# A change to a kernel

A Trainium2 kernel in raw Bass. Each change is traced through the code before it is run; then its result is given, and at the end why.

## The inputs

From the reference program:

~~~python
D_MODEL = 2048
BATCH = 1
SEQ = 128
DEPTH = 1
DEC_BATCH = 1
DEC_SEQ = 512
PAST_LEN = 256
GRID_W = 64
N_HEADS = 16
N_KV_HEADS = 4
HEAD_DIM = 128
Q_GROUP = N_HEADS // N_KV_HEADS
ATTN_WIDTH = N_HEADS * HEAD_DIM
KV_WIDTH = N_KV_HEADS * HEAD_DIM
WINDOW = 128
BLOCK = 128
CONV_WIDTH = D_MODEL // 2
CONV_KERNEL = 31
N_EXPERTS = 16
D_EXPERT = D_MODEL // 2
EC_FACTOR = 2
ROPE_BASE = 10000.0
EPS = 1e-6
N_MOD = 6
NEG = -1e30
SPLITS = (2 * CONV_WIDTH,
          2 * CONV_WIDTH + ATTN_WIDTH,
          2 * CONV_WIDTH + ATTN_WIDTH + KV_WIDTH,
          2 * CONV_WIDTH + ATTN_WIDTH + 2 * KV_WIDTH,
          2 * CONV_WIDTH + ATTN_WIDTH + 2 * KV_WIDTH + D_MODEL)
IN_COLS = 2 * CONV_WIDTH + ATTN_WIDTH + 2 * KV_WIDTH + 2 * D_MODEL
kernel_name = "hybrid_diffusion_conformer_swa_ec_step"
_drawn_inputs = setup_inputs
def setup_inputs(seed: int = 0) -> dict:
    key = jax.random.key(seed)
    ks = jax.random.split(key, 32)
    f32 = jnp.float32
    nrm = lambda k, shp, s: jax.random.normal(k, shp, f32) * s
    D = D_MODEL
    return {
        "x_prompt": nrm(ks[0], (BATCH, SEQ, D), 1.0),
        "x_sample": nrm(ks[1], (DEC_BATCH, DEC_SEQ, D), 1.0),
        "c": nrm(ks[2], (DEC_BATCH, D), 1.0),
        "cache_k": nrm(ks[3], (DEC_BATCH, DEPTH, PAST_LEN, N_KV_HEADS, HEAD_DIM), 1.0),
        "cache_v": nrm(ks[4], (DEC_BATCH, DEPTH, PAST_LEN, N_KV_HEADS, HEAD_DIM), 1.0),
        "c_ctx": nrm(ks[5], (D,), 1.0),
        "w_ada": nrm(ks[6], (DEPTH, D, N_MOD * D), 0.5 * D ** -0.5),
        "b_ada": nrm(ks[7], (DEPTH, N_MOD * D), 0.01),
        "norm1_g": 1.0 + nrm(ks[8], (DEPTH, D), 0.01),
        "w_in": nrm(ks[9], (DEPTH, D, IN_COLS), D ** -0.5),
        "conv_dw": nrm(ks[10], (DEPTH, CONV_KERNEL, CONV_WIDTH), CONV_KERNEL ** -0.5),
        "conv_dw_b": nrm(ks[11], (DEPTH, CONV_WIDTH), 0.01),
        "conv_ln_g": 1.0 + nrm(ks[12], (DEPTH, CONV_WIDTH), 0.01),
        "conv_ln_b": nrm(ks[13], (DEPTH, CONV_WIDTH), 0.01),
        "w_conv_out": nrm(ks[14], (DEPTH, CONV_WIDTH, D), CONV_WIDTH ** -0.5),
        "attn_sink": nrm(ks[15], (DEPTH, N_HEADS), 0.5),
        "w_attn_out": nrm(ks[16], (DEPTH, ATTN_WIDTH, D), ATTN_WIDTH ** -0.5),
        "w_out": nrm(ks[17], (DEPTH, D, D), D ** -0.5),
        "norm2_g": 1.0 + nrm(ks[18], (DEPTH, D), 0.01),
        "w_router": nrm(ks[19], (DEPTH, D, N_EXPERTS), D ** -0.5),
        "b_router": nrm(ks[20], (DEPTH, N_EXPERTS), 0.01),
        "w_exp_gate": nrm(ks[21], (DEPTH, N_EXPERTS, D, D_EXPERT), D ** -0.5),
        "w_exp_up": nrm(ks[22], (DEPTH, N_EXPERTS, D, D_EXPERT), D ** -0.5),
        "w_exp_down": nrm(ks[23], (DEPTH, N_EXPERTS, D_EXPERT, D), D_EXPERT ** -0.5),
        "final_norm_g": 1.0 + nrm(ks[24], (D,), 0.01),
    }
def setup_inputs(seed=0):
    import zlib
    import numpy as np
    out = dict(_drawn_inputs(seed))
    spreads = {}
    factors = {'cache_k': 6.151,
     'cache_v': 5.115,
     'b_ada': 4.327,
     'norm1_g': 5.971,
     'conv_dw_b': 8.0,
     'conv_ln_g': 8.0,
     'conv_ln_b': 8.0,
     'attn_sink': 8.0,
     'norm2_g': 8.0,
     'b_router': 8.0,
     'final_norm_g': 5.661}
    for name, (base, spread) in spreads.items():
        noise = np.random.default_rng([zlib.crc32(name.encode()), seed]).standard_normal(out[name].shape)
        drawn = base * np.exp(spread * noise) if base else spread * noise
        out[name] = __import__('jax').numpy.asarray(drawn.astype(out[name].dtype))
    for name, factor in factors.items():
        out[name] = (out[name] * factor).astype(out[name].dtype)
    return out
~~~

## The kernel

This version passes the check below. Parts that the changes do not touch are left out, as marked.

~~~python
import concourse.bass as bass
from concourse import mybir
from concourse.alu_op_type import AluOpType as ALU
F32 = mybir.dt.float32
F32R = mybir.dt.float32r
U32 = mybir.dt.uint32
ACT = mybir.ActivationFunctionType
AX = mybir.AxisListType.X
ds = bass.ds
D = 2048
KT = D // 128
NL = 512
NC = 128
N = NL + NC
PAST = 256
NH, NKV, HD = 16, 4, 128
GROUP = NH // NKV
CW = D // 2
CT = CW // 128
TAPS = 31
PAD = TAPS // 2
NE = 16
FT = (D // 2) // 128
CAPL, CAPC = 2 * NL // NE, 2 * NC // NE
CAP = CAPL + CAPC
EPS = 1e-6
SCALE = HD ** -0.5
NEG = -1e30
HALF = N // 2
ZW = PAD + NL + 2 * PAD + NC + PAD
CO = ZW - 2 * PAD
UNIT = 2048
RAW, SPL = 4, 2
A1, QN, GN, SN, TN, CN, ON = 2 * KT, 24, 16, 32, 16, 8, 16
ADA = 6 * KT
U = 4
US = 8
G_Q = A1
G_G = G_Q + QN
G_S = G_G + GN
G_T = G_S + 3 * SN
G_C = G_T + TN
G_O = G_C + CN
G_E = G_O + ON
CREDIT = SPL
CONDW = 62
SLOTS = CAP
PIECES = 2 * KT + 2 * FT
EU = PIECES // 2
ERING = 12
LEAD = ERING - 2
AHEAD = 3
ROW = D + 16
TURNS = 6
def ada_use(j):
    return raw_use(j if j < 2 else j + 2, 0, 1, 0, 0)
def ada_of(j):
    return j // 2 + (KT if j % 2 else 0)
def raw_use(first, stride, body, i, k):
    at = first + stride * k
    return at % RAW, at // RAW + i * (body * stride // RAW)
def build(nc, a, out):
    def sem(name):
        return nc.alloc_semaphore(name)
# ... lines 65 to 68 left out
    Y0 = S0 + 2 * SPL * UNIT * 4
    Z0 = 229344
    names = {}
    def at(name, shape, dtype, offset):
        offset = (offset + 31) // 32 * 32
        names[name] = nc.alloc_sbuf_tensor_at(name, shape, dtype, offset=offset)
        size = 4
        for x in shape[1:]:
            size *= x
        assert offset + size <= Z0, (name, offset + size)
        return names[name], offset + size
# ... lines 80 to 85 left out
    SMALL = o
# ... lines 87 to 96 left out
    ident, o = at("ident", [128, 128], F32, o)
    ones, o = at("ones", [128, 128], F32, o)
# ... lines 99 to 152 left out
    xres, o = at("xres", [128, 3, N], F32, o)
    sq, o = at("sq", [128, N], F32, o)
    ssum, o = at("ssum", [128, N], F32, o)
    xst, o = at("xst", [128, 2, 5, 128], F32, o)
    zst, o = at("zst", [128, 2, 5, 128], F32, o)
    cprod, _ = at("cprod", [128, 2, NE, KT], F32, o - N * 4)
    wrg, o = at("wrg", [128, 2, KT, NE], F32, o)
    wr, o = at("wr", [128, KT, NE], F32, o)
    assert o <= ON0, (o, ON0)
    shslot, o = at("shslot", [SLOTS, D], F32, ON0)
    g2slot, o = at("g2slot", [SLOTS, D], F32, o)
    cst, o = at("cst", [128, 5, NE], F32, o)
    brow, o = at("brow", [128, NE], F32, o)
    csum, o = at("csum", [128, 2, NE], F32, o)
    rstat, o = at("rstat", [128, 4, 5], F32, o)
    assert o <= SMALL - 512, (o, SMALL)
    stage, o = at("stage", [128, 3, 2, KT], F32, ON0 + 6 * N * 4)
    rowsb, o = at("rowsb", [96, 128], F32, o)
    assert o <= ON0 + 2 * D * 4
    lg5, o = at("lg5", [128, 5, NE], F32, Y0)
    sm5b, o = at("sm5b", [128, 5], F32, o)
    rs16, o = at("rs16", [128, 5, 16], F32, o)
    work, o = at("work", [16, N], F32, o)
    vals, o = at("vals", [16, SLOTS], F32, o)
    idxu, o = at("idxu", [16, SLOTS], U32, o)
    idxf, o = at("idxf", [16, SLOTS], F32, o)
    gate_all, o = at("gate_all", [SLOTS, NE], F32, o)
    idx_all, o = at("idx_all", [SLOTS, NE], U32, o)
    xe, o = at("xe", [SLOTS, ROW], F32, o)
# ... lines 182 to 197 left out
    pu = nc.alloc_psum_tensor("pu", [128, 4, 512], F32)
    ps = nc.alloc_psum_tensor("ps", [128, 2, 512], F32)
    pt = nc.alloc_psum_tensor("pt", [128, 2, 512], F32)
    def dr(name, shape):
        return nc.dram_tensor(name, shape, F32).ap()
# ... lines 203 to 220 left out
    const_made, fold_made = sem("const_made"), sem("fold_made")
    cond_ready = sem("cond_ready")
    sq_made, sq_summed = sem("sq_made"), sem("sq_summed")
    norm_mm, norm_t, norm_sq = sem("norm_mm"), sem("norm_t"), sem("norm_sqrt")
    vec_done = sem("vec_done")
    xn_ready = sem("xn_ready")
    h_hi, h_lo = sem("h_hi"), sem("h_lo")
    tabs_loaded = sem("tabs_loaded")
    rope_b, rope_swapped, rope_out, rope_stored = sem("rope_b"), sem("rope_swapped"), sem("rope_out"), sem("rope_stored")
    rope_a = sem("rope_a")
    v_read, v_tr, v_tok, v_stored, vx_stored = sem("v_read"), sem("v_tr"), sem("v_tok"), sem("v_stored"), sem("vx_stored")
    glu_sig, glu_z = sem("glu_sig"), sem("glu_z")
    z_zero = sem("z_zero")
    values_loaded = sem("values_loaded")
    kv_loaded, q_loaded = sem("kv_loaded"), [sem("q_loaded0"), sem("q_loaded1")]
    att_qk, att_nm, att_exp, att_pn = sem("att_qk"), sem("att_nm"), sem("att_exp"), sem("att_pn")
    att_tr, att_pt, att_pv, att_out = sem("att_tr"), sem("att_pt"), sem("att_pv"), sem("att_out")
    att_v = sem("att_v")
    att_stored = [sem("att_stored0"), sem("att_stored1")]
# ... lines 240 to 247 left out
    mix_sum, mix_hi, mix_lo = sem("mix_sum"), sem("mix_hi"), sem("mix_lo")
    x_res = [sem(f"x_res{i}") for i in range(3)]
    res_done, res_sq, res_sum = sem("res_done"), sem("res_sq"), sem("res_sum")
    stage_made, rows_turned, rows_out = sem("stage_made"), sem("rows_turned"), sem("rows_out")
    rows_stored, gscrow_loaded, slots_loaded = sem("rows_stored"), sem("gscrow_loaded"), sem("slots_loaded")
    rt_loaded, wrg_made, cst_sum, cst_mm = sem("rt_loaded"), sem("wrg_made"), sem("cst_sum"), sem("cst_mm")
    post_tr, post_mm, x_turned, z_turned = sem("post_tr"), sem("post_mm"), sem("x_turned"), sem("z_turned")
    acc_stored, z_stored = [sem("acc_stored0"), sem("acc_stored1")], [sem("z_stored0"), sem("z_stored1")]
    sq_mm, rstd_stored = sem("sq_mm"), sem("rstd_stored")
    rt_pe, rt_vec, rt_act = sem("rt_pe"), sem("rt_vec"), sem("rt_act")
    unit_loaded = [sem(f"unit_loaded{i}") for i in range(ERING)]
    ex_hi, ex_lo, ex_mm = sem("ex_hi"), sem("ex_lo"), sem("ex_mm")
    xe_loaded, xe_made = sem("xe_loaded"), sem("xe_made")
    psu_mm, psu_hi, psu_lo = sem("psu_mm"), sem("psu_hi"), sem("psu_lo")
    hid_silu, hid_done = sem("hid_silu"), sem("hid_done")
    y_made, y_free, y_added = sem("y_made"), sem("y_free"), sem("y_added")
    fin_sq, fin_c, fin_root, fin_scaled = sem("fin_sq"), sem("fin_c"), sem("fin_root"), sem("fin_scaled")
    fin_tr, fin_vec, fin_act, fin_stored = sem("fin_tr"), sem("fin_vec"), sem("fin_act"), sem("fin_stored")
    pool_passed, vec_passed = sem("pool_passed"), sem("vec_passed")
    SEGS = [(0, 0, 0, HALF), (HALF, 1, 0, NL - HALF), (NL, 1, NL - HALF, HALF)]
    def att_steps():
        return [(h, j) for h in range(GROUP) for j in range(NL // 128 + 1)]
    STEPS = att_steps()
    NS = len(STEPS)
    CUT = [min(3 * k, NS) for k in range(US + 1)]
    ON_MM = CREDIT + QN + GN + SN + TN + 2 * CN
    def keys_of(j):
        lo, hi = max(0, j - 1), min(NL // 128, j + 2)
        return lo, hi
    def sync_program(sp):
        def load(src, slot, use, first=False):
            if not first:
                sp.wait_ge(raw_freed[slot], 2 * use)
            sp.dma_start(raw[:, slot, :], src).then_inc(raw_loaded[slot], 16)
# ... lines 282 to 305 left out
        def expert_unit(e, j):
            sp.dma_start(ering[:, (j + LEAD) % ERING, :],
                         a["w_experts"][e * EU + j]).then_inc(unit_loaded[(j + LEAD) % ERING], 16)
        for j in range(EU):
            if j < ERING - LEAD:
                sp.wait_ge(raw_freed[j], 2 * (G_E // RAW))
            if j == ERING - LEAD:
                sp.wait_ge(dense_mm, ON_MM + ON)
            if j >= ERING:
                sp.wait_ge(ex_lo, j - ERING + 1)
# ... lines 316 to 324 left out
        for q in range(5):
            for h in range(2):
                sp.wait_ge(fin_vec, 2 * q + h + 1)
                sp.wait_ge(fin_act, 2 * q + h + 1)
                sp.dma_start(out["y"][8 * h:8 * h + 8, :, 128 * q:128 * q + 128].rearrange("k p n -> p k n"),
                             fout[:, q, 8 * h:8 * h + 8, :]).then_inc(fin_stored, 16)
        sp.wait_ge(fin_stored, 16 * 10)
    def pool_program(pool):
        def settle():
            pool.sem_inc(pool_passed, 1)
        pool.memset(ident[:, :], 0.0).then_inc(const_made, 1)
        pool.memset(ones[:, :], 1.0 / D).then_inc(const_made, 1)
        pool.memset(condw[:, :, :], 0.0).then_inc(const_made, 1)
        pool.wait_ge(const_made, 3)
        pool.affine_select(out=ident[:, :], in_=ident[:, :], compare_op=ALU.not_equal, fill=1.0, base=0,
                           pattern=[[-1, 128]], channel_multiplier=1).then_inc(const_made, 1)
        for dst, name in ((bada, "b_ada"), (norms, "norms"), (taps, "taps"), (convp, "convp"),
                          (sinks, "sinks")):
            pool.dma_start(dst[:], a[name]).then_inc(small_loaded, 16)
# ... lines 344 to 347 left out
        def store_v(n):
            pool.wait_ge(v_read, n + 1)
            pool.dma_start(out["v"][n], vst[:, NL:N]).then_inc(vx_stored, 16)
            pool.wait_ge(v_tok, n + 1)
            pool.dma_start(v_d[n], vtk[:, :].rearrange("p (t d) -> p t d", d=HD)).then_inc(v_stored, 16)
        def rotate(n, dst, state=None):
            pool.wait_ge(rope_b, n + 1)
            settle()
            for q in range(4):
                s = q ^ 1
                pool.dma_start(rbs[32 * q:32 * q + 32, :], rb[32 * s:32 * s + 32, :]).then_inc(rope_swapped, 16)
            pool.wait_ge(rope_out, n + 1 + 1)
            settle()
            pool.dma_start(dst, ro[:, :]).then_inc(rope_stored, 16)
            if state is not None:
                pool.dma_start(state, ro[:, NL:N]).then_inc(rope_stored, 16)
# ... lines 364 to 369 left out
        def load_group(i):
            pool.wait_ge(rope_stored, 16 * (2 * NKV + NH))
            pool.wait_ge(v_stored, 16 * NKV)
            load_q(i, 0)
            pool.wait_ge(att_qk, NS * i + 10)
            settle()
            pool.dma_start(ktg[:, 0:N], kT_d[i]).then_inc(kv_loaded, 16)
            pool.dma_start(ktg[:, N:N + PAST], a["cache_k"][i]).then_inc(kv_loaded, 16)
            pool.wait_ge(att_pv, NS * i + 1)
            settle()
            pool.dma_start(vg[:, 0:5, :], v_d[i]).then_inc(values_loaded, 16)
            pool.dma_start(vg[:, 5:7, :], a["cache_v"][i]).then_inc(values_loaded, 16)
        def load_q(i, h):
            pool.wait_ge(att_qk, NS * i + 5 * h + 5)
            settle()
            pool.dma_start(qh[:, h % 2, :], qT_d[i * GROUP + h]).then_inc(q_loaded[h % 2], 16)
# ... lines 386 to 408 left out
        def gate_load(m, which):
            pool.dma_start(gl[:, m % 2, :], th_d[which * KT + m]).then_inc(gl_loaded[m % 2], 16)
# ... lines 411 to 434 left out
        def load_x(t):
            pool.dma_start(xres[:, t % 3, :], a["x"][:, t, :]).then_inc(x_res[t % 3], 16)
        pool.wait_ge(dense_mm, ON_MM)
        for t in range(3):
# ... lines 439 to 450 left out
        for t in range(ON):
            cols = slice(128 * t, 128 * t + 128)
            if t + 3 < ON:
                pool.wait_ge(post_mm, t + 1)
                pool.wait_ge(res_sq, t + 1)
                load_x(t + 3)
# ... lines 457 to 462 left out
        def gather(e):
            pool.indirect_dma_start(xe[:, :], None, z_d[:, :],
                                    bass.IndirectOffsetOnAxis(ap=idx_all[:, e:e + 1], axis=0)).then_inc(xe_loaded, 16)
        def scatter(e):
            pool.indirect_dma_start(acc_d[:, :], bass.IndirectOffsetOnAxis(ap=idx_all[:, e:e + 1], axis=0), ysl[:, :],
                                    None, compute_op=ALU.add).then_inc(y_added, 16)
        for b in range(2):
            pool.wait_ge(z_stored[b], 16 * (ON // 2))
            pool.wait_ge(acc_stored[b], 16 * (ON // 2))
        pool.wait_ge(rstd_stored, 16)
        pool.wait_ge(rt_vec, RV_END)
# ... lines 474 to 485 left out
    RV_RSTD = 7
    RV_LOGITS = 11
    RV_AFF = 14
    RV_TOP = RV_AFF + 3 * (CAPL // 8) - 1 + 3 * (CAPC // 8) - 1 + 2
    RV_END = RV_TOP + 2
    def tensor_program(pe):
        def ada_unit(slot, use, u, bank, read=None):
            pe.wait_ge(raw_loaded[slot], 16 * (use + 1))
            if read is not None:
                pe.wait_ge(mod_ready, read)
            for kt in range(KT):
                g = 32 * (kt % 4)
                last = nc.tensor.matmul(bank[g:g + 32, 0:128], condw[:, kt, 30 - 2 * u:62 - 2 * u],
                                        raw[:, slot, kt * 128:kt * 128 + 128], start=u == 0 and kt < 4,
                                        stop=kt >= KT - 4, skip_group_check=True)
            last.then_inc(raw_freed[slot], 2)
        def row_out(bank, row, read, n):
            pe.wait_ge(ada_read, read)
            nc.tensor.matmul(bank[:, 128:128 + 2 * n], row, fold[:, 0:2 * n], start=True,
                             stop=True).then_inc(ada_turned, 1)
        def dense(d, p, dk, pk, hi, lo, k0, k1, off, kts):
            for kt in range(k0, k1):
                w = off + kt * 128
                for c in range(2):
                    o = pu[:, 2 * pk + c, 0:HALF]
                    cols = slice(c * HALF, c * HALF + HALF)
                    nc.tensor.matmul(o, whi[:, dk, w:w + 128], hi[:, kt, cols], start=kt == 0, stop=False)
                    nc.tensor.matmul(o, whi[:, dk, w:w + 128], lo[:, kt, cols], start=False, stop=False)
                    last = nc.tensor.matmul(o, wlo[:, dk, w:w + 128], hi[:, kt, cols], start=False,
                                            stop=kt == kts - 1)
            if k1 == kts:
                last.then_inc(dense_mm, 1)
        def dense_start(d, p, i=0, body=0):
            pe.wait_ge(hi_ready, d + 1)
            pe.wait_ge(lo_ready, d + 1)
            pe.wait_ge(psum_free[p % 2], i * (body // 2) + (p // 2 + 1))
        def mean_over_channels(src, dst, width, signal):
            for c in range(2):
                last = nc.tensor.matmul(dst[:, c, 0:width], ones[:, :], src[:, c * width:(c + 1) * width],
                                        start=True, stop=True)
            last.then_inc(signal, 1)
# ... lines 527 to 535 left out
        def first_units(kt):
            for d in range(2):
                if kt == 0:
                    dense_start(d, d)
                pe.wait_ge(h_hi, kt + 1)
                pe.wait_ge(h_lo, kt + 1)
                dense(d, d, d, d, hhi, hlo, kt, kt + 1, 0, KT)
# ... lines 543 to 571 left out
        def qk(i, n):
# ... lines 573 to 583 left out
            else:
                nc.tensor.matmul(ps[:, 0, 0:NC], qb, ktg[:, NL:N], start=True, stop=True).then_inc(att_qk, 1)
        def qk_past(i, n):
            h, j = STEPS[n]
            if j < NL // 128:
                pe.wait_ge(att_pt, i * NS + n + 1)
                nc.tensor.matmul(ps[:, 1, 0:PAST], qh[:, h % 2, 128 * j:128 * j + 128], ktg[:, N:N + PAST], start=True,
                                 stop=True).then_inc(att_qk, 1)
        def turn(i, n):
            h, j = STEPS[n]
            lo, hi = keys_of(j)
            blocks = hi - lo + 2 if j < 4 else 1
            pe.wait_ge(att_pn, i * NS + (n + 1))
            pe.wait_ge(att_out, i * NS + n + 1)
            for b in range(blocks):
                last = nc.tensor.transpose(pt[:, 0, 128 * b:128 * b + 128] if b < 4 else ps[:, 1, 0:128],
                                           pn[:, 128 * b:128 * b + 128], ident[:, :])
            last.then_inc(att_tr, 1)
        def pv(i, n):
            h, j = STEPS[n]
            lo, hi = keys_of(j)
            vs = [*range(lo, hi), 5, 6] if j < 4 else [4]
            if n == 0:
                pe.wait_ge(values_loaded, i * 32 + 32)
            pe.wait_ge(att_pt, i * NS + (n + 1) + 1)
            for b, v in enumerate(vs):
                last = nc.tensor.matmul(pt[:, 0, 0:128], vg[:, v, :], pt_sb[:, 128 * b:128 * b + 128],
                                        start=b == 0, stop=b == len(vs) - 1)
            last.then_inc(att_pv, 1)
# ... lines 613 to 618 left out
                def part(k0, k1):
                    dense(d, d, k % 2, k % 2, hhi, hlo, k0, k1, 0, KT)
# ... lines 621 to 647 left out
        D_T = QN + GN + SN
# ... lines 649 to 664 left out
        nc.tensor.transpose(ps[0:96, 0, 0:128], stage[:, :, :, :].rearrange("p r s k -> p (r s k)"),
                            ident[:, :]).then_inc(rows_turned, 1)
        pe.wait_ge(ln_hi, CT)
        pe.wait_ge(ln_lo, CT)
# ... lines 669 to 675 left out
        def post(t):
            pe.wait_ge(res_done, t + 1)
            if t:
                pe.wait_ge(x_turned, t)
                pe.wait_ge(z_turned, t)
            for q in range(5):
                last = nc.tensor.transpose(ps[:, q // 4, 128 * (q % 4):128 * (q % 4) + 128],
                                           xres[:, t % 3, 128 * q:128 * q + 128], ident[:, :])
            last.then_inc(post_tr, 1)
            if t == 0:
                pe.wait_ge(cst_sum, 1)
                nc.tensor.matmul(pt[:, 0, 0:2 * NE], ones[:, :], csum[:, :, :].rearrange("p s e -> p (s e)"),
                                 start=True, stop=True).then_inc(cst_mm, 1)
                pe.wait_ge(wrg_made, 1)
            for q in range(5):
                last = nc.tensor.matmul(pt[:, 1, NE * q:NE * q + NE], xres[:, t % 3, 128 * q:128 * q + 128],
                                        wrg[:, q // 4, t, :], start=t == 0 and q == 0, stop=t == ON - 1,
                                        skip_group_check=True)
            last.then_inc(post_mm, 1)
        for t in range(ON):
            d, p = D_T + TN + CN + t, D_T + TN + 2 * CN + t
            dense_start(d, p)
            dense(d, p, t % 2, t % 2, hhi, hlo, 0, KT, 0, KT)
            if t:
                post(t - 1)
        post(ON - 1)
        pe.wait_ge(res_sum, ON)
        for q in range(5):
            last = nc.tensor.matmul(pt[:, 1, 5 * NE + q:5 * NE + q + 1], ssum[:, 128 * q:128 * q + 128], ones[:, 0:1],
                                    start=False, stop=True, skip_group_check=True)
        last.then_inc(sq_mm, 1)
        pe.wait_ge(x_turned, ON)
        pe.wait_ge(z_turned, ON)
        pe.wait_ge(rt_vec, RV_AFF)
        for q in range(5):
            last = nc.tensor.transpose(ps[0:16, q // 4, 128 * (q % 4):128 * (q % 4) + 128], lg5[:, q, :], ident[:, :])
        last.then_inc(rt_pe, 1)
        pe.wait_ge(rt_vec, RV_TOP)
        nc.tensor.transpose(pt[0:SLOTS, 0, 0:NE], vals[:, :], ident[0:16, 0:16])
        nc.tensor.transpose(pt[0:SLOTS, 0, NE:2 * NE], idxf[:, :], ident[0:16, 0:16]).then_inc(rt_pe, 1)
        def slots_turn(g, made, turn, bank):
            pe.wait_ge(xe_made, made)
            pe.wait_ge(psu_lo, turn + 1)
            for k in range(4):
                c = 128 * (4 * g + k)
                last = nc.tensor.transpose(ps[:, bank, SLOTS * k:SLOTS * k + SLOTS], xe[:, c:c + 128],
                                           ident[0:SLOTS, 0:SLOTS])
            last.then_inc(psu_mm, 1)
        def hid_turn(made, turn, bank):
            pe.wait_ge(hid_done, made)
            pe.wait_ge(psu_lo, turn + 1)
            for k in range(4):
                last = nc.tensor.transpose(ps[:, bank, SLOTS * k:SLOTS * k + SLOTS], hid[:, 128 * k:128 * k + 128],
                                           ident[0:SLOTS, 0:SLOTS])
            last.then_inc(psu_mm, 1)
# ... lines 731 to 771 left out
    def scalar_program(act):
        def split_hi(slot, use, d, dk):
            act.wait_ge(raw_loaded[slot], 16 * (use + 1))
            act.wait_ge(dense_mm, d_done(d))
            nc.scalar.copy(whi[:, dk, :], raw[:, slot, :]).then_inc(hi_ready, 1)
            act.wait_ge(hi_ready, d + 1)
            act.sem_inc(raw_freed[slot], 1)
        def ada_read_out(slot, use, bank, row):
            act.wait_ge(raw_freed[slot], 2 * use + 2)
            nc.scalar.copy(row, bank[:, 0:128]).then_inc(ada_read, 1)
        for freed in (att_exp, att_pt, att_out):
            act.sem_inc(freed, 1)
# ... lines 784 to 792 left out
        def modulated_hi(kt):
            act.wait_ge(xn_ready, kt + 1)
            nc.scalar.copy(hhi[:, kt, :], xin[:, kt, :]).then_inc(h_hi, 1)
        rows = (row0, row1)
        for j in range(A1):
# ... lines 798 to 807 left out
        def ahead(i, k, body, first, stride, d0, count, nxt):
            if isinstance(i, int) and i * body + k + 2 >= count:
                if nxt is None:
                    return None
                m = i * body + k + 2 - count
                return (*raw_use(nxt, 1, U, 0, m), d0 + count + m)
            return (*raw_use(first, stride, body, i, k + 2), i * body + (d0 + k + 2))
        scalar_program.ahead = ahead
        for d in range(2 * NKV):
            if d < NKV:
# ... lines 818 to 821 left out
                nc.scalar.copy(vst[:, :].rearrange("p (c n) -> p c n", c=2),
                               pu[:, 2 * (d % 2):2 * (d % 2) + 2, 0:HALF]).then_inc(v_read, 1)
                act.wait_ge(v_read, d + 1)
                act.sem_inc(psum_free[d % 2], 1)
            if 1 <= d <= NKV:
                n = d - 1
                act.wait_ge(v_tr, n + 1)
                if n:
                    act.wait_ge(v_stored, 16 * n)
                nc.scalar.copy(vtk[:, 0:640], pt[:, :, :].rearrange("p b n -> p (b n)")[:, 0:640]).then_inc(v_tok, 1)
            split_hi(*raw_use(G_Q, 1, U, 0, d + 2), d + 2, d % 2)
        with act.Fori(2 * NKV // U, QN // U) as i:
# ... lines 834 to 836 left out
        def glu(i, k):
            n = i * U + k
            if k % 2 == 0:
                act.wait_ge(dense_mm, n + (QN + 1 + CREDIT))
                act.wait_ge(glu_z, i * (U // 2) + k // 2 + 1)
                nc.scalar.activation(gsig[:, :].rearrange("p (c n) -> p c n", c=2),
                                     pu[:, 2 * (k % 2):2 * (k % 2) + 2, 0:HALF], ACT.Sigmoid).then_inc(glu_sig, 1)
                act.wait_ge(glu_sig, i * (U // 2) + k // 2 + 1)
                act.sem_inc(psum_free[0], 1)
# ... lines 846 to 872 left out
        def turned(i, n):
            h, j = STEPS[n]
            lo, hi = keys_of(j)
            w = 128 * (hi - lo + 2) if j < 4 else 128
            act.wait_ge(att_tr, i * NS + (n + 1) + 1)
            last = nc.scalar.copy(pt_sb[:, 0:min(w, 512)], pt[:, 0, 0:min(w, 512)])
            if w > 512:
                last = nc.scalar.copy(pt_sb[:, 512:w], ps[:, 1, 0:w - 512])
            last.then_inc(att_pt, 1)
        def head_out(i, n):
            act.wait_ge(att_pv, i * NS + (n + 2))
            if n >= 2:
                act.wait_ge(att_stored[n % 2], (i * (NS // 2) + n // 2) * 16)
            nc.scalar.copy(ao[:, n % 2, :], pt[:, 0, 0:128]).then_inc(att_out, 1)
        def stage_s(i):
            def next_unit(k):
                slot, use, d2 = ahead(i, k, US, G_S, 3, QN + GN, SN, G_T)
                split_hi(slot, use, d2, k % 2)
# ... lines 891 to 923 left out
        D_T = QN + GN + SN
        act.wait_ge(dense_mm, D_T + CREDIT)
        for m in range(KT):
            act.wait_ge(attn_loaded[m // 2 % 4], 16 * (m // 8 + 1))
            nc.scalar.copy(hhi[:, m, :], att8[:, m % 8, :]).then_inc(attn_hi, 1)
        def ln_squares():
            for m in range(CT):
                act.wait_ge(ln_c, 1 + m + 1)
                if m >= 2:
                    act.wait_ge(ln_sum2, m - 1)
                nc.scalar.activation(lq[:, m % 2, 0:CO], zt[:, m, 0:CO], ACT.Square).then_inc(ln_sq, 1)
        def ln_root():
            act.wait_ge(ln_c, LN_R)
            nc.scalar.activation(ls2[:, 0:CO], ls3[:, 0:CO], ACT.Sqrt).then_inc(norm_sq, 1)
        def ln_swish():
            act.wait_ge(ln_c, LN_RSTD)
            for m in range(CT):
# ... lines 941 to 949 left out
                if m == 0:
                    act.wait_ge(ln_c, LN_RSTD + CT)
                nc.scalar.copy(ahi[:, m, :], row[:, 0:N]).then_inc(ln_hi, 1)
        def finish_split(t, base_d, first, n_next, n):
            if t + 2 < n:
                split_hi(*raw_use(first, 1, U, 0, t + 2), base_d + t + 2, t % 2)
            elif n_next is not None:
                split_hi(*raw_use(n_next, 1, U, 0, t + 2 - n), base_d + t + 2, t % 2)
# ... lines 958 to 966 left out
        for m in range(KT):
            act.wait_ge(mix_sum, m + 1)
            nc.scalar.copy(hhi[:, m, :], (lt2 if m % 2 else lt1)[:, 0:N]).then_inc(mix_hi, 1)
            if m % 2:
                c = m // 2
                finish_split(c, D_T + TN, G_C, G_O, CN)
        flat = ps[:, :, :].rearrange("p b n -> p (b n)")[:, 0:N].rearrange("p (t c) -> p t c", c=128)
        def tokens_out(t):
            act.wait_ge(post_tr, t + 1)
            if t >= 2:
                act.wait_ge(acc_stored[t % 2], 16 * (t // 2))
            nc.scalar.copy(xst[:, t % 2, :, :], flat).then_inc(x_turned, 1)
        for t in range(ON):
            if t:
                tokens_out(t - 1)
            act.wait_ge(res_done, t + 1)
            if t:
                act.wait_ge(res_sum, t)
            nc.scalar.activation(sq[:, :], xres[:, t % 3, :], ACT.Square).then_inc(res_sq, 1)
            finish_split(t, D_T + TN + CN, G_O, None, ON)
        tokens_out(ON - 1)
        act.wait_ge(rt_vec, 2)
        nc.scalar.activation(rstat[:, 0, :], rstat[:, 1, :], ACT.Sqrt).then_inc(rt_act, 1)
        act.wait_ge(rt_vec, RV_LOGITS)
        nc.scalar.activation(lg5[:, :, :], lg5[:, :, :], ACT.Exp).then_inc(rt_act, 1)
        def unit_hi(e, j):
            slot = (j + LEAD) % ERING
            act.wait_ge(unit_loaded[slot], 32 * e + 16 * (j // ERING + 1))
            nc.scalar.copy(ehi[:, j % AHEAD, :], ering[:, slot, :]).then_inc(ex_hi, 1)
        def turned_hi(dst, turn, bank):
            act.wait_ge(psu_mm, turn + 1)
            nc.scalar.copy(dst, ps[:, bank, 0:4 * SLOTS].rearrange("p (k s) -> p k s", k=4)).then_inc(psu_hi, 1)
        def silu(e, h):
            act.wait_ge(ex_mm, e * EU + 8 * (h + 1))
            nc.scalar.activation(hid[:, :], pu[0:SLOTS, 2 * h, :], ACT.Silu).then_inc(hid_silu, 1)
        act.wait_ge(dense_mm, ON_MM + ON)
        for j in range(AHEAD):
            unit_hi(0, j)
# ... lines 1005 to 1036 left out
    def d_done(d):
        D_C = QN + GN + SN + TN
        if isinstance(d, int):
            prev = d - SPL
            if prev < D_C:
                return prev + 1 + CREDIT
            if prev < D_C + CN:
                return D_C + 2 * (prev - D_C + 1) + CREDIT
            return prev + CN + 1 + CREDIT
        return d + (1 + CREDIT - SPL)
    LN_R = 1 + CT + 2
    LN_RSTD = LN_R + 4
    ln_sum2 = sem("ln_sum2")
    def vector_program(vec):
        chain = [0]
        def link(ins):
            chain[0] += 1
            ins.then_inc(vec_done, 1)
            vec.wait_ge(vec_done, chain[0])
        def split_lo(slot, use, d, dk):
            vec.wait_ge(hi_ready, d + 1)
            nc.vector.tensor_tensor(wlo[:, dk, :], raw[:, slot, :], whi[:, dk, :].bitcast(F32),
                                    ALU.subtract).then_inc(lo_ready, 1)
            vec.wait_ge(lo_ready, d + 1)
            vec.sem_inc(raw_freed[slot], 1)
# ... lines 1062 to 1070 left out
        def add_bias(turned, rows, bank, n):
            vec.wait_ge(ada_turned, turned)
            nc.vector.tensor_tensor(mod[:, rows, :], bank[:, 128:128 + 2 * n].rearrange("p (a c) -> p a c", c=2),
                                    bada[:, rows].unsqueeze(2).to_broadcast([128, n, 2]), ALU.add).then_inc(mod_ready, 1)
# ... lines 1075 to 1094 left out
        for kt in range(KT):
            link(nc.vector.tensor_tensor(xin[:, kt, :], xin[:, kt, :], rstd[:, :], ALU.mult))
            add_bias(kt + 1, slice(kt, kt + KT + 1, KT), pt[:, kt % 2, :], 2)
            vec.wait_ge(mod_ready, kt + 1)
            link(nc.vector.scalar_tensor_tensor(out=gsc[:, kt, :], in0=mod[:, KT + kt, :], scalar=1.0,
# ... lines 1100 to 1103 left out
                                    ALU.mult, ALU.add).then_inc(xn_ready, 1)
            vec.wait_ge(h_hi, kt + 1)
            nc.vector.tensor_tensor(hlo[:, kt, :], xin[:, kt, :], hhi[:, kt, :].bitcast(F32),
                                    ALU.subtract).then_inc(h_lo, 1)
        def rotate(i, d, k, n):
            vec.wait_ge(dense_mm, d + (1 + CREDIT))
            src = pu[:, 2 * (k % 2):2 * (k % 2) + 2, 0:HALF]
            vec.wait_ge(rope_out, n + 1)
            nc.vector.tensor_tensor(ra[:, :].rearrange(c2, c=2), src, cost[:, :].rearrange(c2, c=2),
                                    ALU.mult).then_inc(rope_a, 1)
            nc.vector.tensor_tensor(rb[:, :].rearrange(c2, c=2), src, sint[:, :].rearrange(c2, c=2),
                                    ALU.mult).then_inc(rope_b, 1)
            vec.wait_ge(rope_b, n + 1)
            vec.sem_inc(psum_free[k % 2], 1)
            vec.wait_ge(rope_swapped, n * 64 + 64)
            if i is None:
                stored = 32 * n
            else:
                stored = n * 16 + 16 * NKV
# ... lines 1123 to 1163 left out
        def maxima(i, n):
            h, j = STEPS[n]
            lo, hi = keys_of(j)
            w = 128 * (hi - lo)
            s = i * NS + n
            vec.wait_ge(att_qk, s + 11)
            v = i * (4 * NS) + 4 * n
            if j < 4:
                nc.vector.reduce_max(mx[:, 0:1], ps[:, 1, 0:PAST], AX).then_inc(att_v, 1)
                vec.wait_ge(att_v, v + 1)
                vec.sem_inc(vec_passed, 1)
                m0 = 128 if j == 0 else 0
                nc.vector.tensor_tensor_reduce(out=sm[:, 0:w], in0=ps[:, 0, 0:w], in1=mask[:, m0:m0 + w], scale=1.0,
                                               scalar=mx[:, 0:1], op0=ALU.add, op1=ALU.max,
                                               accum_out=mx[:, 1:2]).then_inc(att_v, 1)
            else:
                nc.vector.reduce_max(mx[:, 1:2], ps[:, 0, 0:NC], AX).then_inc(att_v, 2)
            vec.wait_ge(att_v, v + 2)
            nc.vector.tensor_scalar(nm[:, 0:1], mx[:, 1:2], -SCALE, negsink[:, ds(i * GROUP + h, 1)], ALU.mult,
                                    ALU.min).then_inc(att_nm, 1)
        def normalise(i, n):
            h, j = STEPS[n]
            lo, hi = keys_of(j)
            w = 128 * (hi - lo) + PAST if j < 4 else NC
            v = i * (4 * NS) + 4 * n
            vec.wait_ge(att_exp, i * NS + (n + 1) + 1)
            nc.vector.reduce_sum(rd[:, 0:1], dn[:, 0:3 if j < 4 else 2], AX).then_inc(att_v, 1)
            vec.wait_ge(att_v, v + 3)
            nc.vector.reciprocal(rd[:, 1:2], rd[:, 0:1]).then_inc(att_v, 1)
            vec.wait_ge(att_v, v + 4)
            vec.wait_ge(att_tr, i * NS + n + 1)
            nc.vector.tensor_scalar(pn[:, 0:w], pe_[:, 0:w], rd[:, 1:2], None, ALU.mult).then_inc(att_pn, 1)
# ... lines 1196 to 1216 left out
            def next_unit(k):
                slot, use, d2 = ahead(i, k, US, G_S, 3, QN + GN, SN, G_T)
                split_lo(slot, use, d2, k % 2)
# ... lines 1220 to 1236 left out
        D_T = QN + GN + SN
# ... lines 1238 to 1248 left out
        def finish_split(t, base_d, first, n_next, n):
            if t + 2 < n:
                split_lo(*raw_use(first, 1, U, 0, t + 2), base_d + t + 2, t % 2)
            elif n_next is not None:
                split_lo(*raw_use(n_next, 1, U, 0, t + 2 - n), base_d + t + 2, t % 2)
        lnc = [0]
        def ln(ins):
            lnc[0] += 1
            ins.then_inc(ln_c, 1)
        def ln_link(ins):
            ln(ins)
            vec.wait_ge(ln_c, lnc[0])
        def ln_mean():
            vec.wait_ge(conv_done, TAPS * CT + 1)
            nc.vector.tensor_reduce(ls1[:, 0:CO], zt[:, :, 0:CO].rearrange("p m c -> p c m"), AX,
                                    ALU.add).then_inc(ln_sum, 1)
# ... lines 1265 to 1293 left out
        def ln_low():
            for m in range(CT):
                vec.wait_ge(ln_hi, m + 1)
                row = lt2 if m % 2 else lt1
                nc.vector.tensor_tensor(alo[:, m, :], row[:, 0:N], ahi[:, m, :].bitcast(F32),
                                        ALU.subtract).then_inc(ln_lo, 1)
# ... lines 1300 to 1343 left out
        def tokens_z(t):
            vec.wait_ge(x_turned, t + 1)
            if t == 0:
                vec.wait_ge(gscrow_loaded, 16)
            if t >= 2:
                vec.wait_ge(z_stored[t % 2], 16 * (t // 2))
            cols = slice(128 * t, 128 * t + 128)
            nc.vector.tensor_tensor(zst[:, t % 2, 0:4, :], ps[:, 0, :].rearrange("p (t c) -> p t c", c=128),
                                    gscrow[:, 0, cols].unsqueeze(1).to_broadcast([128, 4, 128]), ALU.mult)
            nc.vector.tensor_tensor(zst[:, t % 2, 4, :], ps[:, 1, 0:128], gscrow[:, 1, cols],
                                    ALU.mult).then_inc(z_turned, 1)
        for t in range(ON):
# ... lines 1356 to 1365 left out
            vec.wait_ge(res_done, t + 1)
            vec.sem_inc(psum_free[t % 2], 1)
            if t:
                tokens_z(t - 1)
            finish_split(t, D_T + TN + CN, G_O, None, ON)
            if t == 0:
                vec.wait_ge(rt_loaded, 32)
                for s in range(2):
                    nc.vector.tensor_tensor(cprod[:, s, :, :], wr[:, :, :].rearrange("p k e -> p e k"),
                                            mod[:, 3 * KT:4 * KT, s].unsqueeze(1).to_broadcast([128, NE, KT]), ALU.mult)
                    last = nc.vector.tensor_tensor(wrg[:, s, :, :], wr[:, :, :],
                                                   gsc[:, :, s].unsqueeze(2).to_broadcast([128, KT, NE]), ALU.mult)
                last.then_inc(wrg_made, 1)
                vec.wait_ge(wrg_made, 1)
                nc.vector.tensor_reduce(csum[:, :, :], cprod[:, :, :, :], AX, ALU.add).then_inc(cst_sum, 1)
            if t == 1:
                vec.wait_ge(cst_mm, 1)
                for s, q0, q1 in ((0, 0, 4), (1, 4, 5)):
                    shape = [128, q1 - q0, NE]
                    nc.vector.scalar_tensor_tensor(out=cst[:, q0:q1, :],
                                                   in0=pt[:, 0, NE * s:NE * s + NE].unsqueeze(1).to_broadcast(shape),
                                                   scalar=float(D), in1=brow[:, :].unsqueeze(1).to_broadcast(shape),
                                                   op0=ALU.mult, op1=ALU.add)
            vec.wait_ge(res_sq, t + 1)
            if t:
                vec.wait_ge(res_sum, t)
            nc.vector.tensor_tensor(ssum[:, :], ssum[:, :], sq[:, :], ALU.add).then_inc(res_sum, 1)
        tokens_z(ON - 1)
        rv = [0]
        def rt(ins):
            rv[0] += 1
            ins.then_inc(rt_vec, 1)
            vec.wait_ge(rt_vec, rv[0])
        b5 = [128, 5, NE]
        root, inv, ms, w = (rstat[:, n, :] for n in range(4))
        vec.wait_ge(sq_mm, 1)
        rt(nc.vector.tensor_scalar(ms, pt[:, 1, 5 * NE:5 * NE + 5], EPS, None, ALU.add))
        rt(nc.vector.reciprocal(inv, ms))
        vec.wait_ge(rt_act, 1)
        rt(nc.vector.tensor_tensor(w, root, root, ALU.mult))
        rt(nc.vector.tensor_tensor(w, w, ms, ALU.mult))
        rt(nc.vector.tensor_scalar(w, w, -0.5, 1.5, ALU.mult, ALU.add))
        rt(nc.vector.tensor_tensor(root, root, w, ALU.mult))
        rt(nc.vector.tensor_copy(rs16[:, :, :], root.unsqueeze(2).to_broadcast(b5)))
        assert rv[0] == RV_RSTD
        rt(nc.vector.tensor_tensor(lg5[:, :, :], pt[:, 1, 0:5 * NE].rearrange("p (t e) -> p t e", e=NE),
                                   root.unsqueeze(2).to_broadcast(b5), ALU.mult))
        rt(nc.vector.tensor_tensor(lg5[:, :, :], lg5[:, :, :], cst[:, :, :], ALU.add))
        rt(nc.vector.tensor_reduce(sm5b[:, :], lg5[:, :, :], AX, ALU.max))
        rt(nc.vector.tensor_tensor(lg5[:, :, :], lg5[:, :, :], sm5b[:, :].unsqueeze(2).to_broadcast(b5), ALU.subtract))
        assert rv[0] == RV_LOGITS
        vec.wait_ge(rt_act, 2)
        rt(nc.vector.tensor_reduce(sm5b[:, :], lg5[:, :, :], AX, ALU.add))
        rt(nc.vector.reciprocal(sm5b[:, :], sm5b[:, :]))
        rt(nc.vector.tensor_tensor(lg5[:, :, :], lg5[:, :, :], sm5b[:, :].unsqueeze(2).to_broadcast(b5), ALU.mult))
        assert rv[0] == RV_AFF
        vec.wait_ge(rt_pe, 1)
        for src, w0, w1, s0, cap in ((ps[0:16, 0, :], 0, NL, 0, CAPL), (ps[0:16, 1, 0:NC], NL, N, CAPL, CAPC)):
            for r in range(cap // 8):
                s8 = slice(s0 + 8 * r, s0 + 8 * r + 8)
                rt(nc.vector.max(vals[:, s8], src))
                rt(nc.vector.max_index(idxu[:, s8], vals[:, s8], src))
                if r + 1 < cap // 8:
                    rt(nc.vector.match_replace(work[:, w0:w1], vals[:, s8], src, -1.0))
# ... lines 1430 to 1439 left out
        def unit_lo(e, j):
            vec.wait_ge(ex_hi, e * EU + (j + 1))
            slot = (j + LEAD) % ERING
            nc.vector.tensor_tensor(elo[:, j % AHEAD, :], ering[:, slot, :], ehi[:, j % AHEAD, :].bitcast(F32),
                                    ALU.subtract).then_inc(ex_lo, 1)
        def turned_lo(dst, hi, turn, bank):
            vec.wait_ge(psu_hi, turn + 1)
            nc.vector.tensor_tensor(dst, ps[:, bank, 0:4 * SLOTS].rearrange("p (k s) -> p k s", k=4), hi.bitcast(F32),
                                    ALU.subtract).then_inc(psu_lo, 1)
        def modulate(e, g):
            vec.wait_ge(xe_loaded, 16 * (e + 1) if isinstance(e, int) else e * 16 + 16)
            cols = slice(512 * g, 512 * g + 512)
            nc.vector.scalar_tensor_tensor(out=xe[:, cols], in0=xe[:, cols], scalar=xe[:, D:D + 1], in1=shslot[:, cols],
                                           op0=ALU.mult, op1=ALU.add).then_inc(xe_made, 1)
        def gated(e, h):
            vec.wait_ge(hid_silu, 2 * e + (h + 1))
            gate = gate_all[:, e:e + 1] if isinstance(e, int) else gate_all[:, ds(e, 1)]
            nc.vector.scalar_tensor_tensor(out=hid[:, :], in0=pu[0:SLOTS, 2 * h + 1, :], scalar=gate, in1=hid[:, :],
                                           op0=ALU.mult, op1=ALU.mult).then_inc(hid_done, 1)
        def slots_y(e, h):
            vec.wait_ge(ex_mm, e * EU + (20 + 4 * h))
            if h == 0:
                vec.wait_ge(y_free, e + 1)
            cols = slice(1024 * h, 1024 * h + 1024)
            nc.vector.tensor_tensor(ysl[:, cols].rearrange(c2, c=2), pu[0:SLOTS, 2 * h:2 * h + 2, :],
                                    g2slot[:, cols].rearrange(c2, c=2), ALU.mult).then_inc(y_made, 1)
# ... lines 1466 to 1494 left out
        def fc_link(ins):
            fc[0] += 1
            ins.then_inc(fin_c, 1)
            vec.wait_ge(fin_c, fc[0])
        ss, inv, root, ms = (fst[:, n, 0:5] for n in range(4))
# ... lines 1500 to 1507 left out
        def channels_out(q):
            for h in (1, 3):
                vec.wait_ge(fin_tr, 4 * q + h + 1)
                nc.vector.tensor_tensor(fout[:, q, 4 * h:4 * h + 4, :],
                                        pu[:, h, :].rearrange("p (k n) -> p k n", k=4),
                                        norms[:, 2, 4 * h:4 * h + 4, 0:1].to_broadcast([128, 4, 128]),
                                        ALU.mult).then_inc(fin_vec, 1)
# ... lines 1515 to 1522 left out
        def _(sp):
            sync_program(sp)
        @block.gpsimd
        def _(pool):
            pool_program(pool)
        @block.tensor
        def _(pe):
            tensor_program(pe)
        @block.scalar
        def _(act):
            scalar_program(act)
        @block.vector
        def _(vec):
            vector_program(vec)
def laid_out(x):
    import numpy as np
    def f(v):
        return np.ascontiguousarray(v)
    def blocks(w, m=1):
        k, n = w.shape
        v = w.reshape(k // 128, 128, n // 128 // m, m, 128).transpose(2, 1, 3, 0, 4)
        return f(v).reshape(n // 128 // m, 128, -1)
    def per_channel(v):
        return f(np.asarray(v).reshape(-1, 128).T)
# ... lines 1547 to 1573 left out
    def columns(w, m):
        k, n = w.shape
        return w.reshape(k // 128, 128, n // m, m).transpose(2, 0, 1, 3)
# ... lines 1577 to 1579 left out
        both = np.concatenate([g, u], axis=3).reshape(2 * KT, 128, 1024)
# ... lines 1581 to 1606 left out
def kernel(**inputs):
# ... lines 1608 to 1613 left out
    for name, v in host.items():
        arrays[f"in_{name}"] = v
        args[name] = nc.dram_tensor(f"in_{name}", v.shape, F32, kind="ExternalInput").ap()
    outs = {"y": (KT, 128, N), "k": (NKV, 128, NC), "v": (NKV, 128, NC)}
    oaps = {n: nc.dram_tensor(f"out_{n}", s, F32, kind="ExternalOutput").ap() for n, s in outs.items()}
# ... lines 1619 to 1626 left out
~~~

## The check

Each version is built for the chip and then run in the instruction-level simulator with its race detector on. The run must end, and the outputs must be finite and agree with the reference within bounds. A version can fail by a data race, a semaphore race, a deadlock, NaN or inf, wrong values, a read of memory that it has not written, or a refusal by the build. The simulator fills memory that was never written with NaN and refuses most reads of bytes that still belong to an earlier tile. The race detector takes semaphore waits and drains, with what follows from them, as order. Queue order serves between TensorE's matmuls and transposes, except in the row-tile case below; on another engine it does not order a compute instruction's write after an earlier compute instruction's read, whatever the distance. It also counts as data races, when nothing orders them, two engines on one PSUM bank and 32-partition quadrant, reads included; two matmuls from different row tiles of one tiling mode into one bank and quadrant; and two Pool instructions in which different Q7 cores both read or both write the same 16 partitions, the cores being counted from each operand's start partition. A wait on an engine's compute instruction covers its earlier compute instructions. Most reads of SBUF or PSUM bytes last written under another tensor's name are refused, padding included.

## Change 1, to the kernel above

~~~diff
--- before.py
+++ after.py
@@ -169,7 +169,8 @@
     stage, o = at("stage", [128, 3, 2, KT], F32, ON0 + 6 * N * 4)
     rowsb, o = at("rowsb", [96, 128], F32, o)
     assert o <= ON0 + 2 * D * 4
-    lg5, o = at("lg5", [128, 5, NE], F32, Y0)
+    lgt, o = at("lgt", [128, 256], F32, Y0)
+    lg5, o = at("lg5", [128, 5, NE], F32, o)
     sm5b, o = at("sm5b", [128, 5], F32, o)
     rs16, o = at("rs16", [128, 5, 16], F32, o)
     work, o = at("work", [16, N], F32, o)
@@ -227,7 +228,6 @@
     h_hi, h_lo = sem("h_hi"), sem("h_lo")
     tabs_loaded = sem("tabs_loaded")
     rope_b, rope_swapped, rope_out, rope_stored = sem("rope_b"), sem("rope_swapped"), sem("rope_out"), sem("rope_stored")
-    rope_a = sem("rope_a")
     v_read, v_tr, v_tok, v_stored, vx_stored = sem("v_read"), sem("v_tr"), sem("v_tok"), sem("v_stored"), sem("vx_stored")
     glu_sig, glu_z = sem("glu_sig"), sem("glu_z")
     z_zero = sem("z_zero")
@@ -254,6 +254,7 @@
     post_tr, post_mm, x_turned, z_turned = sem("post_tr"), sem("post_mm"), sem("x_turned"), sem("z_turned")
     acc_stored, z_stored = [sem("acc_stored0"), sem("acc_stored1")], [sem("z_stored0"), sem("z_stored1")]
     sq_mm, rstd_stored = sem("sq_mm"), sem("rstd_stored")
+    lgt_zero, lgt_made, lg_turned = sem("lgt_zero"), sem("lgt_made"), sem("lg_turned")
     rt_pe, rt_vec, rt_act = sem("rt_pe"), sem("rt_vec"), sem("rt_act")
     unit_loaded = [sem(f"unit_loaded{i}") for i in range(ERING)]
     ex_hi, ex_lo, ex_mm = sem("ex_hi"), sem("ex_lo"), sem("ex_mm")
@@ -263,7 +264,7 @@
     y_made, y_free, y_added = sem("y_made"), sem("y_free"), sem("y_added")
     fin_sq, fin_c, fin_root, fin_scaled = sem("fin_sq"), sem("fin_c"), sem("fin_root"), sem("fin_scaled")
     fin_tr, fin_vec, fin_act, fin_stored = sem("fin_tr"), sem("fin_vec"), sem("fin_act"), sem("fin_stored")
-    pool_passed, vec_passed = sem("pool_passed"), sem("vec_passed")
+    passed = sem("passed")
     SEGS = [(0, 0, 0, HALF), (HALF, 1, 0, NL - HALF), (NL, 1, NL - HALF, HALF)]
     def att_steps():
         return [(h, j) for h in range(GROUP) for j in range(NL // 128 + 1)]
@@ -331,7 +332,7 @@
         sp.wait_ge(fin_stored, 16 * 10)
     def pool_program(pool):
         def settle():
-            pool.sem_inc(pool_passed, 1)
+            pool.sem_inc(passed, 1)
         pool.memset(ident[:, :], 0.0).then_inc(const_made, 1)
         pool.memset(ones[:, :], 1.0 / D).then_inc(const_made, 1)
         pool.memset(condw[:, :, :], 0.0).then_inc(const_made, 1)
@@ -688,8 +689,9 @@
                                  start=True, stop=True).then_inc(cst_mm, 1)
                 pe.wait_ge(wrg_made, 1)
             for q in range(5):
-                last = nc.tensor.matmul(pt[:, 1, NE * q:NE * q + NE], xres[:, t % 3, 128 * q:128 * q + 128],
-                                        wrg[:, q // 4, t, :], start=t == 0 and q == 0, stop=t == ON - 1,
+                g, c = 32 * (q % 4), 128 * (q // 4)
+                last = nc.tensor.matmul(pt[g:g + NE, 1, c:c + 128], wrg[:, q // 4, t, :],
+                                        xres[:, t % 3, 128 * q:128 * q + 128], start=t == 0 and q < 4, stop=t == ON - 1,
                                         skip_group_check=True)
             last.then_inc(post_mm, 1)
         for t in range(ON):
@@ -701,9 +703,14 @@
         post(ON - 1)
         pe.wait_ge(res_sum, ON)
         for q in range(5):
-            last = nc.tensor.matmul(pt[:, 1, 5 * NE + q:5 * NE + q + 1], ssum[:, 128 * q:128 * q + 128], ones[:, 0:1],
-                                    start=False, stop=True, skip_group_check=True)
+            last = nc.tensor.matmul(pt[:, 0, 192 + q:193 + q], ssum[:, 128 * q:128 * q + 128], ones[:, 0:1],
+                                    start=q == 0, stop=True, skip_group_check=True)
         last.then_inc(sq_mm, 1)
+        pe.wait_ge(lgt_made, 2)
+        nc.tensor.matmul(pu[:, 0, 0:128], lgt[:, 0:128], ident[:, :], start=True, stop=True, skip_group_check=True)
+        last = nc.tensor.matmul(pu[:, 0, 128:160], lgt[:, 128:256], ident[:, 0:32], start=False, stop=True,
+                                skip_group_check=True)
+        last.then_inc(lg_turned, 1)
         pe.wait_ge(x_turned, ON)
         pe.wait_ge(z_turned, ON)
         pe.wait_ge(rt_vec, RV_AFF)
@@ -985,6 +992,11 @@
             nc.scalar.activation(sq[:, :], xres[:, t % 3, :], ACT.Square).then_inc(res_sq, 1)
             finish_split(t, D_T + TN + CN, G_O, None, ON)
         tokens_out(ON - 1)
+        act.wait_ge(post_mm, ON)
+        act.wait_ge(lgt_zero, 1)
+        for g, w in ((0, 256), (64, 128)):
+            last = nc.scalar.copy(lgt[g:g + NE, 0:w], pt[g:g + NE, 1, 0:w])
+        last.then_inc(lgt_made, 1)
         act.wait_ge(rt_vec, 2)
         nc.scalar.activation(rstat[:, 0, :], rstat[:, 1, :], ACT.Sqrt).then_inc(rt_act, 1)
         act.wait_ge(rt_vec, RV_LOGITS)
@@ -1110,7 +1122,7 @@
             src = pu[:, 2 * (k % 2):2 * (k % 2) + 2, 0:HALF]
             vec.wait_ge(rope_out, n + 1)
             nc.vector.tensor_tensor(ra[:, :].rearrange(c2, c=2), src, cost[:, :].rearrange(c2, c=2),
-                                    ALU.mult).then_inc(rope_a, 1)
+                                    ALU.mult).then_inc(passed, 1)
             nc.vector.tensor_tensor(rb[:, :].rearrange(c2, c=2), src, sint[:, :].rearrange(c2, c=2),
                                     ALU.mult).then_inc(rope_b, 1)
             vec.wait_ge(rope_b, n + 1)
@@ -1171,7 +1183,7 @@
             if j < 4:
                 nc.vector.reduce_max(mx[:, 0:1], ps[:, 1, 0:PAST], AX).then_inc(att_v, 1)
                 vec.wait_ge(att_v, v + 1)
-                vec.sem_inc(vec_passed, 1)
+                vec.sem_inc(passed, 1)
                 m0 = 128 if j == 0 else 0
                 nc.vector.tensor_tensor_reduce(out=sm[:, 0:w], in0=ps[:, 0, 0:w], in1=mask[:, m0:m0 + w], scale=1.0,
                                                scalar=mx[:, 0:1], op0=ALU.add, op1=ALU.max,
@@ -1378,6 +1390,8 @@
                 last.then_inc(wrg_made, 1)
                 vec.wait_ge(wrg_made, 1)
                 nc.vector.tensor_reduce(csum[:, :, :], cprod[:, :, :, :], AX, ALU.add).then_inc(cst_sum, 1)
+            if t == 3:
+                nc.vector.memset(lgt[:, :], 0.0).then_inc(lgt_zero, 1)
             if t == 1:
                 vec.wait_ge(cst_mm, 1)
                 for s, q0, q1 in ((0, 0, 4), (1, 4, 5)):
@@ -1390,6 +1404,11 @@
             if t:
                 vec.wait_ge(res_sum, t)
             nc.vector.tensor_tensor(ssum[:, :], ssum[:, :], sq[:, :], ALU.add).then_inc(res_sum, 1)
+        vec.wait_ge(post_mm, ON)
+        vec.wait_ge(lgt_zero, 1)
+        for g in (32, 96):
+            last = nc.vector.tensor_copy(lgt[g:g + NE, 0:128], pt[g:g + NE, 1, 0:128])
+        last.then_inc(lgt_made, 1)
         tokens_z(ON - 1)
         rv = [0]
         def rt(ins):
@@ -1399,7 +1418,7 @@
         b5 = [128, 5, NE]
         root, inv, ms, w = (rstat[:, n, :] for n in range(4))
         vec.wait_ge(sq_mm, 1)
-        rt(nc.vector.tensor_scalar(ms, pt[:, 1, 5 * NE:5 * NE + 5], EPS, None, ALU.add))
+        rt(nc.vector.tensor_scalar(ms, pt[:, 0, 192:197], EPS, None, ALU.add))
         rt(nc.vector.reciprocal(inv, ms))
         vec.wait_ge(rt_act, 1)
         rt(nc.vector.tensor_tensor(w, root, root, ALU.mult))
@@ -1408,7 +1427,8 @@
         rt(nc.vector.tensor_tensor(root, root, w, ALU.mult))
         rt(nc.vector.tensor_copy(rs16[:, :, :], root.unsqueeze(2).to_broadcast(b5)))
         assert rv[0] == RV_RSTD
-        rt(nc.vector.tensor_tensor(lg5[:, :, :], pt[:, 1, 0:5 * NE].rearrange("p (t e) -> p t e", e=NE),
+        vec.wait_ge(lg_turned, 1)
+        rt(nc.vector.tensor_tensor(lg5[:, :, :], pu[:, 0, 0:160].rearrange("p (t e) -> p t e", e=32)[:, :, 0:NE],
                                    root.unsqueeze(2).to_broadcast(b5), ALU.mult))
         rt(nc.vector.tensor_tensor(lg5[:, :, :], lg5[:, :, :], cst[:, :, :], ALU.add))
         rt(nc.vector.tensor_reduce(sm5b[:, :], lg5[:, :, :], AX, ALU.max))
~~~

### Trace

1. Hunks in order.
- Memory: `lgt` [128,256] F32 takes 1024 bytes at `Y0`, and `lg5` and its followers move up by 1024.
- Semaphores: `rope_a`, `pool_passed` and `vec_passed` become one `passed`; `lgt_zero`, `lgt_made` and `lg_turned` are new.
- `post(t)`: the router product is turned round to `pt[g:g+NE, 1, c:c+128]`, with `wrg` stationary and `xres` moving.
- Square sums go to `pt[:, 0, 192+q]` with their own start.
- Two identity matmuls go from `lgt` to `pu[:, 0, 0:160]`.
- Scalar copies rows 0:16 and 64:80 of `pt` bank 1 into `lgt`; Vector copies 32:48 and 96:112.
- Vector zeroes `lgt` at t == 3.
- `ms` reads `pt[:, 0, 192:197]`, and the logits read `pu` after `lg_turned`.

2. Shapes in `post`. For q=0..3, g = 0, 32, 64, 96 and c = 0; for q=4, g = 0 and c = 128. The stationary operand `wrg[:, q // 4, t, :]` is [128,16] and the moving one is [128,128], so the output is [16,128] with K=128. All contract over the full rows, so no two row tiles meet. The start partitions are legal column tiles, the positions `ada_unit` uses with `bank[g:g+32, 0:128]`.

3. Does a start wipe another partial sum? The Trainium skill's PSUM page says a first matmul clears bits over the bank times the quadrants it writes. At t=0, q=0 clears quadrant 0, q=1 quadrant 1, and so on through q=3. q=4 has start False: its columns 128:256 in quadrant 0 are clear from q=0, so it overwrites and sets them. At t=7 and t=15 every matmul adds. M=16 sets bits for a whole quadrant's columns, yet nothing uses partitions 16 to 31 of those quadrants. The sums hold.

4. Square sums. `start=q == 0` clears bank 0 bits in all quadrants; q=1..4 use disjoint columns and overwrite. The data in `pt[:, 0, 0:32]` stays, and its reader ran at t == 1 on Vector. PE has passed `pe.wait_ge(res_sum, ON)`, and increment 16 comes from a later Vector instruction. That closes both the bank conflict and the overwrite.

5. Evacuation. Scalar waits `post_mm` 16 and `lgt_zero` 1; Vector waits the same. Scalar reads bank 1 quadrants 0 and 2, Vector quadrants 1 and 3. Do they collide? Collision is per bank and quadrant, so they do not. PE may at that time write `pt` bank 0 (square sums), another bank. Scalar's w is 256 for g=0, covering q=4, and 128 for g=64. All these PSUM elements were written by matmuls. The SBUF destinations are disjoint rows.

6. Is all of `lgt` defined for PE? The memset covers [128,256] under the name `lgt`, and both copiers wait on it. `pe.wait_ge(lgt_made, 2)` needs one increment from each engine, with no third one. Each increment sits on the engine's second copy, and a wait covers the first. No NaN enters the K=128 contraction.

7. Identity products. First: out[token, 32q+e] = lgt[32q+e, token]. Second: with `ident[:, 0:32]`, out[token, 128+e] = lgt[e, 128+token], which is q=4. The first start clears bank 0 of `pu`; columns 128:160 then overwrite. The view `(t e)` with e=32 cut to 0:16 gives [128,5,16], matching `b5`. Columns 144:160 are zeros and go unread. Token tile and expert order agree with the old `lg5`.

8. Is `pu` bank 0 free? Dense t=14 used banks 0 and 1, t=15 banks 2 and 3. `post(15)` waits `res_done` 16, after Vector's last reads. Afterwards PE waits `rt_vec` RV_AFF = 14, while the new read is the eighth `rt`; expert matmuls follow in program order, so they cannot overwrite it. Only one input of that `tensor_tensor` is PSUM; `root` is SBUF.

9. Deadlock. PE `post(15)` needs `x_turned` 15 and `z_turned` 15, both produced inside the t=15 trips of Scalar and Vector. Vector then waits `post_mm` 16 before `tokens_z(15)`, and `post(15)` does not need that. Scalar passes `tokens_out(15)`, copies, and only then waits `rt_vec` 2. PE gives `sq_mm` without `lgt_made`, then `lg_turned` after both copies. Vector goes through `tokens_z(15)`, `ms`, the root chain and `lg_turned`. The PE wait on `z_turned` ON follows `lg_turned` and is met by a step Vector has already done. No cycle.

10. `pt` bank 0 again: Vector reads 192:197 in `ms`; PE's next printed writes there wait `RV_TOP`. Ordered.

11. The shared `passed`: increments come from Pool `settle`, Vector's `ra` product and Vector's `sem_inc`. Could a wait be met by the wrong one? No printed line waits on `passed`, nor did any printed line wait on the three removed names. The `ra` readers are in left-out lines, but the later `vec.wait_ge(rope_b, n + 1)` covers the earlier `ra` write as before. The semaphore count rises by one net; the total cannot be formed.

12. The early write to `Y0`. Before, these bytes were taken by `lg5` and its followers after `sq_mm`; now at t == 3. Vector has by then waited `res_done` 4, after the dense products of t=3, so PE reads of earlier phases are over, and its `split_lo` waits on `hi_ready` cover Scalar's mixing copies. What shared those bytes (lines 99 to 152) is left out, so a longer-lived tenant such as `gscrow` cannot be excluded or claimed.

13. Space. Everything chained behind `lgt` moves 1024 bytes. Lines 182 to 197 are left out and `Y0` itself is not numeric here, so the total against `Z0` cannot be formed. Starts stay multiples of 32. Each shifted tensor keeps its own writers, and no printed tensor is placed at a fixed offset inside that chain.

14. Weighing. No fault was met on printed lines. The riskiest access is the memset of `lgt` at t == 3 over formerly used bytes, ordered by Vector's wait on `res_done` 4 as far as the print shows; next is the paired read of `pt` bank 1, closed by separate quadrants. The forecast is that the kernel should pass, with doubt left for hidden tenants of `Y0` and space.

Verdict before the run: it passes the check (chance of passing: 77 in 100).

### Result

The version passed the check. It also gave the right result on a Trainium2 chip.

## Why change 1 passed

A near version failed with a data race:

~~~text
PsumBankConflict: PSUM bank conflict (core 0): DVE READ(pt) and the earlier PE WRITE(pt) both use PSUM bank 6, partitions 0-31, and nothing orders them: the earlier instruction is PE instruction #13255 and engine DVE is only synchronized with PE instructions through #13253.
Prior Instruction I-9483 :  PE Matmult out=[dt.float32@pt_set+128:[[1024, 128], [1, 32]]] in=[dt.float32@ident_64_set:[[128, 128], [1, 32]], dt.float32@lgt_129_set+128:[[256, 128], [1, 128]]] start_tensor_calc=False stop_tensor_calc=True tile_size=(128, 128) tile_position=(0, 0)  update:S[lg_turned]++1
[cut]
~~~

From that version to this one:

~~~diff
--- before.py
+++ after.py
@@ -708,6 +708,6 @@
         last.then_inc(sq_mm, 1)
         pe.wait_ge(lgt_made, 2)
-        nc.tensor.matmul(pt[:, 0, 0:128], lgt[:, 0:128], ident[:, :], start=False, stop=True, skip_group_check=True)
-        last = nc.tensor.matmul(pt[:, 0, 128:160], lgt[:, 128:256], ident[:, 0:32], start=False, stop=True,
+        nc.tensor.matmul(pu[:, 0, 0:128], lgt[:, 0:128], ident[:, :], start=True, stop=True, skip_group_check=True)
+        last = nc.tensor.matmul(pu[:, 0, 128:160], lgt[:, 128:256], ident[:, 0:32], start=False, stop=True,
                                 skip_group_check=True)
         last.then_inc(lg_turned, 1)
@@ -1429,5 +1429,5 @@
         assert rv[0] == RV_RSTD
         vec.wait_ge(lg_turned, 1)
-        rt(nc.vector.tensor_tensor(lg5[:, :, :], pt[:, 0, 0:160].rearrange("p (t e) -> p t e", e=32)[:, :, 0:NE],
+        rt(nc.vector.tensor_tensor(lg5[:, :, :], pu[:, 0, 0:160].rearrange("p (t e) -> p t e", e=32)[:, :, 0:NE],
                                    root.unsqueeze(2).to_broadcast(b5), ALU.mult))
         rt(nc.vector.tensor_tensor(lg5[:, :, :], lg5[:, :, :], cst[:, :, :], ALU.add))
~~~

The place most likely to break is the bank that receives the turned logits. After `vec.wait_ge(sq_mm, 1)` Vector reads `pt[:, 0, 192:197]`. Meanwhile PE needs only `lgt_made` to issue the two identity matmuls, and nothing makes it wait for that read.

The version holds because those matmuls write `pu[:, 0, 0:128]` and `pu[:, 0, 128:160]`. That is another bank, and its dense sums were finished before `post(15)` passed `res_done` 16. Vector reads it only after `vec.wait_ge(lg_turned, 1)`.

In the near version the same matmuls wrote `pt[:, 0, 0:160]`. Its message names a DVE read of `pt` in bank 6 against PE #13255, whose output has 32 columns and which increments `lg_turned`. DVE was synchronized only through #13253, likely the last square-sum matmul, so the read is likely `ms`. Disjoint columns, 192:197 against 128:160, did not help.

The rule is in the message and in the Trainium skill's PSUM page: two engines on one bank and quadrant need an order, whatever the columns. The next printed PE writes to `pt` bank 0 wait for `RV_TOP`. The router partials in `pt` bank 1 are split between Scalar and Vector by quadrant.

The trace in hindsight. The forecast was right. Step 10 decided it: it finds that after the `ms` read the next printed PE writes to `pt` bank 0 wait for `RV_TOP`. Step 8 shows that the turned logits in `pu` bank 0 are safe. Recounted: `RV_AFF` is 14, the logit read is the eighth `rt`, `lgt` takes 1024 bytes, and the semaphores rise by one. The last step ranked the early memset at `Y0` as the riskiest access, though the near version broke at the bank that step 10 covers. Step 12 rested on left-out tenants and step 13 on left-out sizes; the check settles both, and the chip result was also right.

To carry over. When new matmuls are given a PSUM bank that another engine still reads, check that PE waits for that read, even if the columns are disjoint. Otherwise check that the output goes to a bank whose earlier users PE has already waited for.
